# A change to a kernel

A Trainium2 kernel in Tile. Each change is traced through the code before it is run; then its result is given, and at the end why.

## The inputs

From the reference program:

~~~python
D_MODEL = 1024
BATCH = 1
SEQ = 512
DEPTH = 1
CTX_LEN = 256
GRID_W = 64
N_BRANCHES = 2
EPS = 1e-6
F32 = jnp.float32
DN_HEADS = 8
DN_DK = 128
DN_DV = 128
DN_CONV = 5
DN_CHUNK = 64
MLA_HEADS = 8
MLA_Q_RANK = 384
MLA_KV_RANK = 256
MLA_NOPE = 128
MLA_ROPE = 64
MLA_QK_DIM = MLA_NOPE + MLA_ROPE
MLA_V = 128
Q_BLOCK = 128
ROPE_BASE = 10000.0
N_EXPERTS = 16
EC_CAPACITY = 2
EXPERT_FF = 1408
DN_QKV_DIM = 2 * DN_HEADS * DN_DK + DN_HEADS * DN_DV
OFF_Z = DN_QKV_DIM
OFF_ALPHA = OFF_Z + DN_HEADS * DN_DV
OFF_BETA = OFF_ALPHA + 2 * DN_HEADS
OFF_CQ = OFF_BETA + 2 * DN_HEADS
OFF_CKV = OFF_CQ + MLA_Q_RANK
OFF_KROPE = OFF_CKV + MLA_KV_RANK
OFF_GATE = OFF_KROPE + MLA_ROPE
D_IN = OFF_GATE + N_BRANCHES * D_MODEL
IN_OFFSETS = (OFF_Z, OFF_ALPHA, OFF_BETA, OFF_CQ, OFF_CKV, OFF_KROPE, OFF_GATE)
kernel_name = "hybrid_deltanet_mla_ec_moe_dit_block"
_drawn_inputs = setup_inputs
def setup_inputs(seed: int = 0) -> dict:
    key = jax.random.key(seed)
    ks = jax.random.split(key, 26)
    d = D_MODEL
    nrm = lambda k, shape, scale: jax.random.normal(k, shape, F32) * scale
    gain = lambda k, n: 1.0 + 0.02 * jax.random.normal(k, (DEPTH, n), F32)
    dt = jnp.exp(jax.random.uniform(ks[10], (DEPTH, 2, DN_HEADS), F32, math.log(1e-3), math.log(1e-1)))
    return {
        'x': nrm(ks[0], (BATCH, SEQ, d), 1.0),
        'c': nrm(ks[1], (BATCH, d), 1.0),
        'ctx': nrm(ks[2], (BATCH, CTX_LEN, d), 1.0),
        'c_ctx': nrm(ks[3], (d,), 1.0),
        'ada_w': nrm(ks[4], (DEPTH, d, 6 * d), d ** -0.5),
        'ada_b': nrm(ks[5], (DEPTH, 6 * d), 0.02),
        'norm1_g': gain(ks[6], d),
        'norm2_g': gain(ks[7], d),
        'w_in': nrm(ks[8], (DEPTH, d, D_IN), d ** -0.5),
        'conv_w': nrm(ks[9], (DEPTH, DN_CONV, DN_QKV_DIM), DN_CONV ** -0.5),
        'a_log': jnp.log(jax.random.uniform(ks[11], (DEPTH, 2, DN_HEADS), F32, 1.0, 16.0)),
        'dt_bias': dt + jnp.log(-jnp.expm1(-dt)),
        'dn_norm_g': gain(ks[12], DN_DV),
        'w_out_a': nrm(ks[13], (DEPTH, DN_HEADS * DN_DV, d), (DN_HEADS * DN_DV) ** -0.5),
        'q_a_norm_g': gain(ks[14], MLA_Q_RANK),
        'w_uq': nrm(ks[15], (DEPTH, MLA_Q_RANK, MLA_HEADS * MLA_QK_DIM), MLA_Q_RANK ** -0.5),
        'kv_a_norm_g': gain(ks[16], MLA_KV_RANK),
        'w_ukv': nrm(ks[17], (DEPTH, MLA_KV_RANK, MLA_HEADS * (MLA_NOPE + MLA_V)), MLA_KV_RANK ** -0.5),
        'q_norm_g': gain(ks[18], MLA_QK_DIM),
        'k_norm_g': gain(ks[19], MLA_QK_DIM),
        'w_out_b': nrm(ks[20], (DEPTH, MLA_HEADS * MLA_V, d), (MLA_HEADS * MLA_V) ** -0.5),
        'w_o': nrm(ks[21], (DEPTH, d, d), d ** -0.5),
        'router_w': nrm(ks[22], (DEPTH, d, N_EXPERTS), d ** -0.5),
        'w_gate': nrm(ks[23], (DEPTH, N_EXPERTS, d, EXPERT_FF), d ** -0.5),
        'w_up': nrm(ks[24], (DEPTH, N_EXPERTS, d, EXPERT_FF), d ** -0.5),
        'w_down': nrm(ks[25], (DEPTH, N_EXPERTS, EXPERT_FF, d), EXPERT_FF ** -0.5),
    }
def setup_inputs(seed=0):
    import zlib
    import numpy as np
    out = dict(_drawn_inputs(seed))
    spreads = {}
    factors = {'norm1_g': 3.512,
     'norm2_g': 2.926,
     'dn_norm_g': 4.648,
     'q_a_norm_g': 8.0,
     'kv_a_norm_g': 8.0,
     'q_norm_g': 8.0,
     'k_norm_g': 8.0}
    for name, (base, spread) in spreads.items():
        noise = np.random.default_rng([zlib.crc32(name.encode()), seed]).standard_normal(out[name].shape)
        drawn = base * np.exp(spread * noise) if base else spread * noise
        out[name] = jnp.asarray(drawn.astype(out[name].dtype))
    for name, factor in factors.items():
        out[name] = (out[name] * factor).astype(out[name].dtype)
    return out
~~~

## The kernel

This version passes the check below. Parts that the changes do not touch are left out, as marked.

~~~python
import math
from contextlib import ExitStack
from itertools import chain
import numpy as np
import concourse.bass as bass
import concourse.tile as tile
from concourse import mybir
from concourse._compat import with_exitstack
F32 = mybir.dt.float32
F32R = mybir.dt.float32r
BF16 = mybir.dt.bfloat16
AF = mybir.ActivationFunctionType
OP = mybir.AluOpType
AX = mybir.AxisListType
PSUM = bass.MemoryType.PSUM
DRAM = bass.MemoryType.DRAM
P = 128
D = 1024
KT = 8
SEQ = 512
CTX = 256
TOK = SEQ + CTX
NH = 8
EPS = 1e-6
RANK_Q = 384
RANK_KV = 256
ROPE = 64
QKD = 192
NE = 16
CAP = 64
FF = 1408
C_Q, C_K, C_V, C_Z, C_AL, C_CQ, C_CKV, C_KR, C_GT = 0, 1024, 2048, 3072, 4096, 4128, 4512, 4768, 4832
PRM = dict(yh=2, ne=2, me=7, eb=5, xl=4, zr=3.5, ring=(3, 1, 2, 6, 7, 8, 0, 4, 5), d3=3, ma=1, s3=1, r3=1.5, p0=40, h0=41, jc=100, c1=5, c2=1, ql=7, ql2=1, xe='ddap', p2=1, pin=7, qb=1, sl=0, wb=2, da=3, rb=3, mf=0, wv=1, yl=14, ai=4, am=130, ph=112, pp=113, va=110, sc=120, ld=1.22, la=1.0, lm=1.44, cm=1.03, stop=0, seed=None, gc=(0, 0, 4, 16, 16), ch=3, hp=0, rk=20, rz=30, rc=40, rg=25, ra=45, aa=2, lat=1.0, zp=1, gpre=1, ahead=6, rgate=10)
STEP_F = [4, 5, 0, 1, 2, 3]
STEP_B = [5, 4, 3, 2, 1, 0]
_COLS = {}
# ... lines 37 to 39 left out
    parts = [
        ("ident", (p == f)),
        ("nh", np.full((P, 1), -0.5)),
        ("half", np.full((P, 1), 0.5)),
        ("ones", np.ones((P, P))),
        ("nsel16", -1.0 * (p % 32 == np.arange(NE)[None, :])),
# ... lines 46 to 69 left out
CONST = _const_array()
class _Job:
    def __init__(self, gen, after, lock):
        self.gen, self.after, self.need, self.guard = gen, list(after), lock, None
        self.done, self.ready, self.holds = False, 0.0, False
class _Emit:
    def __init__(self):
        self.jobs, self.clock, self.owner = [], 0.0, None
    def add(self, rank, gen, after=(), lock=False):
        j = _Job(gen, after, lock)
        j.rank = rank
        self.jobs.append(j)
        self.jobs.sort(key=lambda x: x.rank)
        return j
# ... lines 84 to 114 left out
    def until(self, *jobs):
        while any(not j.done for j in jobs):
            self.step()
def mm3(nc, out, wh, wl, xh, xl, first, last):
    nc.tensor.matmul(out, wh, xh, start=first, stop=False)
    nc.tensor.matmul(out, wh, xl, start=False, stop=False)
    nc.tensor.matmul(out, wl, xh, start=False, stop=last)
class _Pinned:
    def __init__(self, tc, engine):
        self._tc, self._e = tc, engine
    def __getattr__(self, name):
        f = getattr(self._e, name)
        return lambda *a, **kw: self._tc.keep_in_program_order(f(*a, **kw))
@with_exitstack
def hybrid_block(ctx: ExitStack, tc: tile.TileContext, I, out, dbg=None):
    nc = tc.nc
    dbg = dbg or {}
    def tap(name, ap):
        if name in dbg:
            nc.sync.dma_start(dbg[name], ap)
    def opened(**kw):
        cm = tc.tile_pool(bufs=1, **kw)
        return cm.__enter__(), lambda: cm.__exit__(None, None, None)
    def kept(**kw):
        return ctx.enter_context(tc.tile_pool(bufs=1, **kw))
    LATE = dict(reuse_waits="tile")
    NCST = _COLS["cos"][0]
    cp = kept(name="cp")
    ce, ce_close = opened(name="ce")
    sm_cm = tc.tile_pool(name="sm", bufs=2)
    sm = sm_cm.__enter__()
    dr = kept(name="dr", space=DRAM)
    st_cm = tc.tile_pool(name="st", bufs=2)
    st = st_cm.__enter__()
# ... lines 149 to 152 left out
    def pmm(shape, name):
        return ps.tile(shape, F32, tag="mm", name=name, bufs=2)
    flip = [0]
    def ptr(shape, name):
        flip[0] ^= 1
        return ps.tile(shape, F32, tag=f"t{flip[0]}", name=name)
    def pdn(shape, name):
        return psd.tile(shape, F32, tag="dn", name=name, bufs=4)
    CUT = [0, _COLS["half"][1], _COLS["iota"][1], NCST]
    csts = [pool.tile([P, b - a], F32, name=f"cst{i}") for i, (pool, a, b) in enumerate(zip((cp, cp, ce), CUT, CUT[1:]))]
    nc.sync.dma_start(csts[0], I["cst"][:, 0:CUT[1]])
    def K(n):
        a, b = _COLS[n]
        i = sum(a >= c for c in CUT[1:])
        return csts[i][:, a - CUT[i]:b - CUT[i]]
    ident = K("ident")
    ya_d = [dr.tile([2 * P, SEQ], F32, name=f"ya_d{p}") for p in range(4)]
    yb_d = [dr.tile([2 * P, SEQ], F32, name=f"yb_d{p}") for p in range(4)]
    ma_d = dr.tile([D, SEQ], F32, name="ma_d")
    cq_d = dr.tile([RANK_Q, SEQ], F32, name="cq_d")
    ckv_d = dr.tile([RANK_KV, TOK], F32, name="ckv_d")
    gt_d = dr.tile([2 * D, SEQ], F32, name="gt_d")
    mod_d = dr.tile([2, D], F32, name="mod_d")
    def rsqrt(out_ap, in_ap, scale):
        nc.gpsimd.tensor_scalar(out_ap, in_ap, scale, EPS, op0=OP.mult, op1=OP.add)
        nh = K("nh")
        for _ in range(len(out_ap.shape) - 2):
            nh = nh.unsqueeze(2)
        nc.gpsimd.tensor_tensor(out_ap, out_ap, nh.to_broadcast(list(out_ap.shape)), op=OP.pow)
    cl = ce.tile([P, KT, 32], F32, name="cl")
# ... lines 183 to 186 left out
    abw = gp.tile([P, KT, 96], F32, name="abw")
    alv = gp.tile([P, 2, 16], F32, name="alv")
    vw, vw_close = opened(name="vw")
    vr, vr_close = opened(name="vr")
    VR = vr.tile([P, 2, P], F32, name="VR")
    xn = []
    for t in range(6):
        xt = vw.tile([P, D], F32, name=f"xt{t}")
        src = I["x"][0, t * P:(t + 1) * P, :] if t < 4 else I["ctx"][0, (t - 4) * P:(t - 3) * P, :]
        nc.sync.dma_start(xt, src)
        xn.append(xt)
    row = 0
    VOFF = {}
# ... lines 200 to 210 left out
    ss0 = vr.tile([P, 6], F32, name="ss0")
    junk0 = st.tile([P, D], BF16, tag="whi", name="junk0")
    XT = vr.tile([P, KT, TOK], F32, name="XT")
    VT = cp.tile([P, row], F32, name="VT")
    CW = ce.tile([P, 120], F32, name="CW")
    V = lambda n: VT[:, VOFF[n][0]:VOFF[n][1]]
    CWv = CW.rearrange("p (t f) -> p t f", t=5)
    mods = {}
    def ada(q, raw_tile, banks, ahead):
        raws, pa = [], []
        def load(n):
            for k in range(len(raws), min(KT, n)):
                raw = raw_tile(f"aw{q}_{k}")
                nc.sync.dma_start(raw, I["ada_w"][0, k * P:(k + 1) * P, q * D:(q + 1) * D])
                raws.append(raw)
        for k0 in (0, 4):
# ... lines 227 to 241 left out
        r = cp.tile([P, KT, 2], F32, name=f"mod{q}")
        b0 = VOFF["ada_b"][0] + q * KT
        for k0 in (0, 4):
# ... lines 245 to 251 left out
        yield 0.9, 1, None if q in (2, 5) else "-"
        if q in (2, 5):
            pr = banks([KT, P], f"pr{q}")
            rc = ce.tile([P, KT], F32, name=f"rc{q}")
            nc.vector.tensor_copy(rc, r[:, :, 0])
            nc.tensor.transpose(pr, rc, ident)
            rr = ce.tile([KT, P], F32, name=f"rr{q}")
# ... lines 259 to 261 left out
    def load_split(src, kt, m, name, lo_eng=None, tiles=None):
        raw, wh, wl = tiles or (st.tile([P, kt, m], F32, tag="raw", name=f"raw_{name}", **RAW),
                                st.tile([P, kt, m], F32R, tag="whi", name=f"wh_{name}", **WB),
                                st.tile([P, kt, m], F32R, tag="wlo", name=f"wl_{name}", **WB))
        issued[name] = nc.sync.dma_start(raw, src).ins
        nc.scalar.activation(wh, raw, AF.Copy)
        (lo_eng or nc.gpsimd).tensor_sub(wl, raw, wh.bitcast(F32))
        return wh, wl
    em = _Emit()
    em.tc = tc
    NB = 4
    TE, SE, VE, GP = (_Pinned(tc, e) for e in (nc.tensor, nc.scalar, nc.vector, nc.gpsimd))
    HT = [hp.tile([P, 2, 2, 2, SEQ], F32R, tag=f"h{i}", name=f"ht{i}") for i in range(2)]
    HT = [HT[i // 2][:, i % 2] for i in range(NB)]
    HC = hq.tile([P, 3, 2, 2, CTX], F32R, tag="V", name="hc0")
    HC = [HC[:, i] for i in range(3)] + [hq.tile([P, 2, 2, CTX], F32R, tag="QN", name="hc1")]
    hx = lambda k, l: HT[k // 2][:, k % 2, l]
    hc = lambda k, l: HC[k // 2][:, k % 2, l]
    SEG = ((slice(0, 512), 0), (slice(512, TOK), 1))
    md = ce.tile([P, NB, 2, 2, 2], F32, name="md")
    gs1 = ce.tile([P, NB, 2, 2], F32, name="gs1")
    FIRST = (("k0", C_K), ("q0", C_Q), ("v0", C_V), ("k1", C_K + P))
    first = {}
    aq, raws = [], []
    def load_block(i):
        a = vr.tile([P, 2, KT, 2 * P], F32, tag="aq", name=f"aq{i}", bufs=3)
        for l in (1, 0):
            nc.sync.dma_start(a[:, l], I["ada_w"][0, :, l * D + i * 256:l * D + i * 256 + 256].rearrange("(k p) c -> p k c", p=P))
        aq.append(a)
    def load_first(j):
        nm, c0 = FIRST[j]
        raw = st.tile([P, KT, P], F32, tag="raw", name=f"raw_{nm}")
        nc.sync.dma_start(raw, w_in[:, :, c0:c0 + P])
        raws.append(raw)
    def split_first(j):
        nm, _ = FIRST[j]
        if j < 2:
            w = [st.tile([P, KT, P], F32R, tag=("whi", "wlo")[l], name=f"wf{j}{l}") for l in range(2)]
        else:
            w = [vw.tile([P, KT, P], F32R, tag=f"xt{2 * j - 2 + l}", name=f"wf{j}{l}") for l in range(2)]
        SE.activation(w[0], raws[j], AF.Copy)
        GP.tensor_sub(w[1], raws[j], w[0].bitcast(F32))
        first[nm] = (w, pdn([P, 512], f"pl_{nm}"))
    def vectors():
        pt = ptr([P, 2, P], "ptv")
        TE.transpose(pt[:, 0, :row], VR[:row, 0, :], ident[:row, :row])
        TE.transpose(pt[:, 1, :120], VR[:120, 1, :], ident[:120, :120])
        VE.tensor_copy(VT, pt[:, 0, :row])
        VE.tensor_copy(CW, pt[:, 1, :120])
        SE.activation(cl[:, :, 0:2].rearrange("p k m -> p m k"),
                      VT[:, 0:16].rearrange("p (m k) -> p m k", k=KT), AF.Silu)
    def norm(t):
        SE.activation(junk0, xn[t], AF.Square, accum_out=ss0[:, t:t + 1])
        rsqrt(ss0[:, t:t + 1], ss0[:, t:t + 1], 1.0 / D)
        VE.tensor_scalar(xn[t], xn[t], ss0[:, t:t + 1], None, op0=OP.mult)
    def tokens(k):
        pl = (pmm if k in (4, 5) else pdn)([P, 512], f"pl{k}")
        for t in range(4):
            TE.transpose(pl[:, t * P:(t + 1) * P], xn[t][:, k * P:(k + 1) * P], ident)
        if k < 4:
            VE.tensor_copy(XT[:, k, 0:512], pl)
        else:
            SE.activation(XT[:, k, 0:512], pl, AF.Copy)
    def tokens_ctx(k):
        pc = ptr([P, 256], f"pcx{k}")
        for t in range(2):
            TE.transpose(pc[:, t * P:(t + 1) * P], xn[4 + t][:, k * P:(k + 1) * P], ident)
        SE.activation(XT[:, k, 512:], pc, AF.Copy)
    def modulate(i):
        pa = pmm([P, 512], f"pa{i}")
        for l in (1, 0):
            for k0 in (0, 4):
                for g in range(4):
                    TE.matmul(pa[32 * g:32 * g + 32, l * 256:l * 256 + 256], cl[:, k0 + g, :],
                              aq[i][:, l, k0 + g], start=(k0 == 0), stop=(k0 == 4))
        m = vw.tile([P, 512], F32, tag="ms", name=f"ms{i}", bufs=2)
        SE.activation(m, pa, AF.Copy)
        yield
        pc = ptr([P, 4, P], f"pc{i}")
        for k in range(4):
            TE.transpose(pc[:, k], m[:, k * P:(k + 1) * P], ident)
        VE.tensor_reduce(md[:, i].rearrange("p l k j -> p (l k) j"),
                         pc.rearrange("p k (g j) -> p k j g", g=4)[:, :, 0:2], axis=AX.X, op=OP.add)
        b0 = VOFF["ada_b"][0]
        ab_ = VT[:, b0:b0 + 2 * KT].rearrange("p (l k) -> p l k", l=2)[:, :, 2 * i:2 * i + 2]
        VE.tensor_add(md[:, i], md[:, i], ab_.unsqueeze(3).to_broadcast([P, 2, 2, 2]))
        VE.scalar_tensor_tensor(gs1[:, i], md[:, i, 1], 1.0,
                                V("norm1_g")[:, 2 * i:2 * i + 2].unsqueeze(2).to_broadcast([P, 2, 2]),
                                op0=OP.add, op1=OP.mult)
        yield
        for sl, j in SEG:
            if j:
                yield
            for kk in range(2):
                k, h = 2 * i + kk, (HC if j else HT)[i][:, kk]
                if j == 0:
                    ys[kk] = vw.tile([P, TOK], F32, tag=f"xt{kk}", name=f"hm{k}")
                y = ys[kk]
                SE.activation(h[:, 0], XT[:, k, sl], AF.Identity, bias=md[:, i, 0, kk, j:j + 1],
                              scale=gs1[:, i, kk, j:j + 1])
                VE.tensor_scalar(y[:, sl], XT[:, k, sl], gs1[:, i, kk, j:j + 1], md[:, i, 0, kk, j:j + 1],
                                 op0=OP.mult, op1=OP.add)
                (GP if j else VE).tensor_sub(h[:, 1], y[:, sl], h[:, 0].bitcast(F32))
        yield
    ys = {}
    def begin(i, *names):
        for nm in names:
            w, pl = first[nm]
            for q, l in ((0, 0), (0, 1), (1, 0)):
                for k in (2 * i, 2 * i + 1):
                    TE.matmul(pl, w[q][:, k], hx(k, l), start=(k + q + l == 0), stop=(k == KT - 1 and q == 1))
    load_block(0)
    load_first(0)
    load_first(1)
    load_block(1)
    load_first(2)
    load_block(2)
    load_first(3)
    load_block(3)
    nc.sync.dma_start(abw[:, :, 0:32], w_in[:, :, C_AL:C_AL + 32])
    nc.sync.dma_start(abw[:, :, 32:96], w_in[:, :, C_KR:C_KR + 64])
    nc.sync.dma_start(alv[:, 0], I["a_log"].rearrange("o a b -> o (a b)").to_broadcast([P, 16]))
    nc.sync.dma_start(alv[:, 1], I["dt_bias"].rearrange("o a b -> o (a b)").to_broadcast([P, 16]))
    for i in (1, 2):
        nc.sync.dma_start(csts[i], I["cst"][:, CUT[i]:CUT[i + 1]])
    m = [modulate(i) for i in range(NB)]
    for t in range(4):
        norm(t)
    vectors()
    tokens(0)
    norm(4)
    tokens(1)
    norm(5)
    for k in range(2, KT):
        tokens(k)
    for k in range(2):
        tokens_ctx(k)
    next(m[0])
    split_first(0)
    next(m[0])
    next(m[0])
    split_first(1)
    split_first(2)
    next(m[1])
    next(m[1])
    begin(0, "k0", "q0")
    next(m[1])
    begin(0, "v0")
    begin(1, "k0", "q0", "v0")
    for k in range(2, KT):
        tokens_ctx(k)
    next(m[0])
    split_first(3)
    next(m[2])
    next(m[2])
    begin(0, "k1")
    next(m[2])
    next(m[1])
    begin(2, "k0", "q0")
    next(m[3])
    begin(2, "v0")
    next(m[3])
    begin(1, "k1")
    next(m[3])
    next(m[2])
    begin(2, "k1")
    begin(3, "k0", "q0", "v0", "k1")
    next(m[3])
    vr_close()
    abh = st.tile([P, KT, 96], F32R, tag="whi", name="abh")
    abl = st.tile([P, KT, 96], F32R, tag="wlo", name="abl")
# ... lines 433 to 441 left out
        pc = pmm([P, 256], f"pc_{name}") if ctx_ else None
# ... lines 443 to 455 left out
    ab = st.tile([P, 6, 96], F32, name="ab", bufs=1)
    beta = st.tile(G3, F32, name="beta", bufs=1)
    gg = st.tile(G3, F32, name="gg", bufs=1)
    eg = st.tile(G3, F32, name="eg", bufs=1)
    neg = st.tile(G3, F32, name="neg", bufs=1)
    aT = st.tile(G3, F32, name="aT", bufs=1)
    dss = st.tile(G3, F32, name="dss", bufs=1)
    def gates():
        pl, pc = yield from proj(0, 96, "ab", True, (abh, abl))
        abT = gp.tile([96, TOK], F32, name="abT")
# ... lines 466 to 474 left out
        xg = gp.tile(G3, F32, name="xg")
        e = gp.tile(G3, F32, name="e")
        u = gp.tile(G3, F32, name="u")
        lnu = gp.tile(G3, F32, name="lnu")
# ... lines 479 to 487 left out
        z0 = gp.tile(G3, F32, name="z0")
# ... lines 489 to 504 left out
        dsc = gp.tile(G3, F32, name="dsc")
# ... lines 506 to 519 left out
    junk = st.tile([P, QKD], BF16, name="junk", bufs=1)
    def conv(pl, pc, ft, y, name):
        n_ = TOK if pc is not None else SEQ
        x = cx.tile([P, TOK], F32, tag="cx", name=f"cx_{name}", bufs=3)
        w = lambda j: CWv[:, j, ft:ft + 1]
        segs = [(pl, 0, SEQ)] + ([(pc, SEQ, CTX)] if pc is not None else [])
        for src, o, n in segs:
            nc.scalar.activation(x[:, o:o + n], src, AF.Copy)
        for src, o, n in segs:
# ... lines 529 to 534 left out
    def to_tokens(y, nt, name):
        for t0 in range(0, nt, 4):
            n = min(4, nt - t0)
            p_ = ptr([P, 4, P], f"ptn_{name}{t0}")
            for t in range(n):
                nc.tensor.transpose(p_[:, t], y[:, (t0 + t) * P:(t0 + t + 1) * P], ident)
            yield p_, t0, n
    def power(out_ap, in_ap, which):
        c = K(which)
        for _ in range(len(out_ap.shape) - 2):
            c = c.unsqueeze(2)
        nc.gpsimd.tensor_tensor(out_ap, in_ap, c.to_broadcast(list(out_ap.shape)), op=OP.pow)
    QK, QV, Z = {}, {}, {}
    NK, SK, RQ = {}, {}, {}
    def pair_tiles(p):
        if p in QK:
            return
        pool = dp if p % 2 else dq
        QK[p] = pool.tile([P, 2, 2, TOK], F32, tag="qk", name=f"qk{p}")
        QV[p] = pool.tile([P, 2, SEQ + TOK], F32, tag="qv", name=f"qv{p}")
        NK[p] = sm.tile([P, 6, 2], F32, tag="nk", name=f"nk{p}")
        SK[p] = sm.tile([P, 6, 2], F32, tag="sk", name=f"sk{p}")
        RQ[p] = sm.tile([P, 4, 2], F32, tag="rq_", name=f"rq_{p}")
# ... lines 558 to 562 left out
        pl, pc = yield from proj(C_K + h * P, P, f"k{h}", True)
# ... lines 564 to 586 left out
    def head_v(h):
        p, a = divmod(h, 2)
        pair_tiles(p)
        y = cx.tile([P, TOK], F32, tag="cy", name=f"cy{h}", bufs=1)
        pl, pc = yield from proj(C_V + h * P, P, f"v{h}", True)
        conv(pl, pc, 16 + h, y, f"v{h}")
        yield 0, 8, "-"
        vt = QV[p][:, a, 512:].rearrange("p (t d) -> p t d", d=P)
        for p_, t0, m in to_tokens(y, 6, f"v{h}"):
            nc.vector.tensor_mul(vt[:, t0:t0 + m], p_[:, :m],
                                 SK[p][:, t0:t0 + m, a:a + 1].to_broadcast([P, m, P]))
        yield 0.7, 1, None
    def head_z(h):
        p, a = divmod(h, 2)
        Z[h] = dp.tile([P, SEQ], F32, tag="z", name=f"z{h}", bufs=2)
        pl, _ = yield from proj(C_Z + h * P, P, f"z{h}")
        nc.scalar.activation(Z[h], pl, AF.Silu)
        yield 0, 1, "-"
    def spill(c0, dst, i, nm, ctx_=False):
        pl, pc = yield from proj(c0 + i * P, P, f"{nm}{i}", ctx_)
        f = cx.tile([P, TOK], F32, tag="cx", name=f"f{nm}{i}", bufs=3) if ctx_ or not late else \
            late[0].tile([P, SEQ], F32, tag="f", name=f"f{nm}{i}", bufs=4)
        nc.scalar.activation(f[:, :SEQ], pl, AF.Copy)
        if ctx_:
            nc.scalar.activation(f[:, SEQ:], pc, AF.Copy)
        nc.sync.dma_start(dst[i * P:(i + 1) * P, :], f[:, :TOK if ctx_ else SEQ])
        yield 0, 1, "-"
    late, DN, held = [], {}, []
    def prepare(p):
        qk, qv = QK[p], QV[p]
        if p < 3:
            W = kv.tile([P, 24, P], F32, tag="V", name=f"W{p}")
            A = kv.tile([P, 16, P], F32, tag="A", name=f"A{p}")
            A = [A[:, 0:8], A[:, 8:16]]
        else:
            W = hq.tile([P, 24, P], F32, tag="V", name=f"W{p}")
            A = [hq.tile([P, 8, P], F32, tag="QN", name=f"A{p}0"),
                 late[0].tile([P, 8, P], F32, tag="A", name=f"A{p}1")]
# ... lines 625 to 628 left out
        ik = sm.tile([P, 6, 2], F32, tag="ik", name=f"ik{p}")
        bp = sm.tile([P, 6, 2, 2], F32, tag="bp", name=f"bp{p}")
        dsp = sm.tile([P, 6, 2], F32, tag="dsp", name=f"dsp{p}")
# ... lines 632 to 636 left out
        def decay(t):
            lat = t < 4
            GH = pdn([P, 4, P], f"GH{p}{t}")
# ... lines 640 to 644 left out
            Dm = kv.tile([P, 4, P], F32, tag="D", name=f"D{p}{t}", bufs=2)
# ... lines 646 to 654 left out
        def use(t, GH, Dm):
# ... lines 656 to 666 left out
            if lat:
                Dp = dp.tile([P, 2, P], F32, tag="Dp", name=f"Dp{p}{t}")
# ... lines 669 to 682 left out
    def inverse(p):
        W, A, bp, _ = DN[p]
        inv = dp.tile([P, 3, 32, 32], F32, tag="inv", name=f"inv{p}")
        E = kv.tile([P, 24, 64], F32, tag="E", name=f"E{p}")
# ... lines 687 to 694 left out
        for j in range(31):
            n = 31 - j
            tmp = dp.tile([P, 272], F32, tag="tmp", name=f"tmp{p}{j}", bufs=2)
# ... lines 698 to 703 left out
        VX = inv[:, 0].rearrange("p i m -> p (i m)").rearrange("p (m i) -> p m i", i=32)
        XR = inv[:, 1].rearrange("p i m -> p (i m)").rearrange("p (m i) -> p m i", i=32)
# ... lines 706 to 758 left out
        lo, hi = slice(0, 64), slice(64, 128)
        def first(m0):
            pY = pdn([P, 8, 64], f"pY2{p}{m0}")
            for m in range(m0, m0 + 8):
                dirn = (m // 2) % 2
                rhs = W[lo, m, lo] if dirn else E[lo, m, :]
                nc.tensor.matmul(pY[hi, m - m0], W[lo, m, hi], rhs, start=True, stop=True)
            nc.scalar.activation(Y2[hi, m0:m0 + 8], pY[hi], AF.Copy, scale=-1.0)
# ... lines 767 to 789 left out
        if p == 3:
            A1 = dp.tile([P, 8, P], F32, tag="inv", name="A31")
# ... lines 792 to 794 left out
    def scan(p, zjobs):
# ... lines 796 to 801 left out
        O = dp.tile([P, 4, 2, P], F32, tag="O", name=f"O{p}")
        S = [None, None]
        T = lambda tag, nm, bufs=2: dp.tile([P, 2, P], F32, tag=tag, name=nm, bufs=bufs)
# ... lines 805 to 875 left out
        r = sm.tile([P, 4, 2], F32, name=f"ro{p}", tag="ro")
# ... lines 877 to 885 left out
        while not all(j.done for j in zjobs):
# ... lines 887 to 896 left out
    def add_heads(p, after=()):
        A_jobs[p] = []
        for h in (2 * p, 2 * p + 1):
            for f in (head_k, head_q, head_v):
                j = em.add(PRM['rk'] + p, f(h), after=list(after) + seq[-PRM['ch']:len(seq) - PRM['ch'] + 1], lock=True)
                seq.append(j)
                A_jobs[p].append(j)
# ... lines 904 to 910 left out
    ones_b = cp.tile([P, 2, P], BF16, name="ones_b")
# ... lines 912 to 916 left out
    def raw4(n):
        rot[0] += 1
        return st.tile([P, D], F32, tag=("raw", "whi", "wlo")[rot[0] % 3], name=n)
# ... lines 920 to 932 left out
    def add_ada(qs, rank, after):
        for q in qs:
            aj.append(em.add(rank, ada(q, raw4, pmm, PRM['ahead']), after=after + aj[-1:], lock=True))
            aj[-1].guard = lambda: held
# ... lines 937 to 948 left out
    cqs = ml.tile([P, 3, 2, SEQ], F32R, name="cqs")
    ckvs = ml.tile([P, 2, 2, TOK], F32R, name="ckvs")
    trig = kv.tile([P, 2, 4, ROPE], F32, tag="D", name="trig", bufs=2)
    vecs = kv.tile([P, 4 * P], F32, tag="D", name="vecs", bufs=2)
    gq, gk, mq, rkv, sspe, rkv2 = (vecs[:, a:b] for a, b in zip((0, 192, 384, 388, 394, 400), (192, 384, 388, 394, 400, 406)))
    ke = kv.tile([P, 2048], F32, tag="A", name="ke")
# ... lines 955 to 957 left out
    def rope(eng, x, tmp, rep, outs):
        s5 = sinT.rearrange("p t (a b f) -> p t a b f", a=2, b=2)
        x6 = x.rearrange("p t h (a b f) -> p t h a b f", a=2, b=2)
        t6 = tmp.rearrange("p t h (a b f) -> p t h a b f", a=2, b=2)
        for b in range(2):
            for a_ in range(2):
                eng.tensor_mul(t6[:, :, :, a_, b], x6[:, :, :, a_, 1 - b],
                               s5[:, :, a_, b].unsqueeze(2).to_broadcast([P, 4, rep, 16]))
        eng.tensor_mul(x, x, cosT.unsqueeze(2).to_broadcast([P, 4, rep, ROPE]))
        for o in outs:
            eng.tensor_add(o, x, tmp)
    w_uq = I["w_uq"][0].rearrange("(k p) c -> p k c", p=P)
    w_ukv = I["w_ukv"][0].rearrange("(k p) c -> p k c", p=P)
    WQ, WKV = {}, {}
    def load_wq(p):
        WQ[p] = early[0] if p == 1 else (at if p % 2 else ml).tile([P, 2, 3, 384], F32R, tag="u", name=f"wq{p}")
        for k0, n in ((0, 2), (2, 1)):
            raw = st.tile([P, n, 384], F32, tag="raw", name=f"wqr{p}{k0}")
            nc.sync.dma_start(raw, w_uq[:, k0:k0 + n, p * 384:(p + 1) * 384])
            nc.scalar.activation(WQ[p][:, 0, k0:k0 + n], raw, AF.Copy)
            nc.gpsimd.tensor_sub(WQ[p][:, 1, k0:k0 + n], raw, WQ[p][:, 0, k0:k0 + n].bitcast(F32))
    def load_wkv(p):
        WKV[p] = load_split(w_ukv[:, :, p * 512:(p + 1) * 512], 2, 512, f"ukv{p}")
        held.append(p)
    def compressed():
        rawq = ml.tile([P, 2304], F32, tag="u", name="crawq")[:, 0:1536].rearrange("p (k t) -> p k t", k=3)
        rawk = kv.tile([P, 2, TOK], F32, tag="E", name="crawk")
        sq = ke[:, 0:1536]
        U = kv.tile([P, 24, P], F32, tag="V", name="U_").rearrange("p a t -> p (a t)")
# ... lines 987 to 1000 left out
        for nm, raw, sq, n, nt, dst, gn, sums in (("q", rawq, sq.rearrange("p (k t) -> p k t", k=3), 3, 4, cqs, "q_a_norm_g", mq),
# ... lines 1002 to 1023 left out
            yield 0.6, 0.5 if nm == "q" else 2.5, None
    def split_evac(src, hi, lo):
        nc.scalar.activation(hi, src, AF.Copy)
        nc.vector.tensor_sub(lo, src, hi.bitcast(F32))
    hold = []
    QN_, KN_, VT_, RK_, U_, RQN = {}, {}, {}, {}, {}, {}
    HD, PM = {}, {}
    def prep_q(p):
# ... lines 1032 to 1034 left out
        W_ = WQ[p]
        qn = qno if p % 2 else kv.tile([P, 4, 2, QKD], F32, tag="E", name=f"qn{p}")
        rq = sm.tile([P, 2, 4, 2], F32, tag="rq", name=f"rq{p}")
# ... lines 1038 to 1051 left out
        U = pool.tile([P, 2304], F32, tag="u", name=f"U{p}")
# ... lines 1053 to 1058 left out
    def prep_kv(p):
# ... lines 1060 to 1063 left out
        Vt = (hq if p % 2 else kv).tile([P, 6, 2, 2, P], F32R, tag="V", name=f"V{p}")
        rk = sm.tile([P, 6, 2], F32, tag="rk", name=f"rk{p}")
# ... lines 1066 to 1085 left out
        rkn = sm.tile([P, 6, 2], F32, tag="rkn", name=f"rkn{p}")
# ... lines 1087 to 1091 left out
    def prep_head(h):
# ... lines 1093 to 1096 left out
        if not HD:
            hold.append(hp.tile([P, 4096], F32R, tag="h0", name="kq"))
        kq = hold[0]
        QN = (at if h % 2 else hq).tile([P, 2, SEQ], F32R, tag="QN", name=f"QN{h}")
        QA = kq[:, 3072 + h % 2 * 512:3584 + h % 2 * 512]
        if h % 2:
            KN = at.tile([P, 2, TOK], F32R, tag="KN", name=f"KN{h}")
            KA = at.tile([P, TOK], F32R, tag="KA", name=f"KA{h}")
            KL = at.tile([64, TOK], F32R, tag="KL", name=f"KL{h}")
        else:
            KN, KA, KL = kq[:, 0:1536].rearrange("p (l t) -> p l t", l=2), kq[:, 1536:2304], kq[0:64, 2304:3072]
# ... lines 1108 to 1135 left out
    def scores(h):
        QN, QA, KN, KA, KL = HD[h]
        Pm = early[1][h] if h < 2 else at.tile([P, 4, TOK], F32, tag="Pm", name=f"Pm{h}", bufs=2)
        for t in range(4):
            q_ = slice(t * P, (t + 1) * P)
            mx = sm.tile([P, 4], F32, tag="mx", name=f"mx{h}{t}", bufs=4)
            s_ = pss.tile([P, 2, 512], F32, tag="S", name=f"pS{h}{t}", bufs=2)
# ... lines 1143 to 1159 left out
    def values(h):
        p, a = divmod(h, 2)
        Pm, Vt = PM[h], VT_[p]
        po = ps.tile([P, SEQ], F32, tag="t1", name=f"po{h}")
        prev = None
        for kt_ in range(7):
            if kt_ < 6:
                p_ = ps.tile([P, SEQ], F32, tag="t0", name=f"pPT{h}{kt_}")
                for t in range(4):
                    nc.tensor.transpose(p_[:, t * P:(t + 1) * P], Pm[:, t, kt_ * P:(kt_ + 1) * P], ident)
                PT = at.tile([P, 2, SEQ], F32R, tag="PT", name=f"PT{h}{kt_}", bufs=2) if h or kt_ > 1 else early[2][kt_]
# ... lines 1171 to 1183 left out
    def add_pair(p):
        prev = [jh[2 * p - 3]] if p > 1 else [jc]
        jq[p] = em.add(PRM['pp'] if p else PRM['p0'], prep_q(p), after=prev)
        jkv[p] = em.add(PRM['pp'] if p else PRM['p0'], prep_kv(p), after=prev + ([jv[2 * p - 3]] if p > 1 else []))
    def add_prep(h):
        p = h // 2
        jh[h] = em.add(PRM['ph'] if h else PRM['h0'], prep_head(h), after=[jq[p], jkv[p]] + ([js[h - 2]] if h > 1 else []) +
                       ([jh[h - 1]] if h % 2 else []), lock=True)
    def add_att(h):
        js[h] = em.add(PRM['sc'], scores(h), after=[jh[h]] + ([js[h - 1]] if h else []) + ([jv[h - 2]] if h > 1 else []))
        jv[h] = em.add(PRM['va'], values(h), after=[js[h]] + ([jv[h - 1]] if h else []))
    add_pair(0)
    em.until(*zj[3])
    odd = hp.tile([P, 4096], F32, tag="h1", name="odd")
# ... lines 1198 to 1204 left out
    at, at_close = opened(name="at", **LATE)
    early = [at.tile([P, 2, 3, 384], F32R, tag="u", name="wq1"),
             [at.tile([P, 4, TOK], F32, tag="Pm", name=f"Pm{h}", bufs=2) for h in range(2)],
             [at.tile([P, 2, SEQ], F32R, tag="PT", name=f"PT0{k}", bufs=2) for k in range(2)]]
# ... lines 1209 to 1224 left out
    def load_y(tiles, src, nm):
        for k in range(4):
            raw = st.tile([P, 2, SEQ], F32, tag="raw", name=f"yraw{nm}{k}", **RAW)
            nc.sync.dma_start(raw, src[k].rearrange("(k p) t -> p k t", p=P))
            y = tiles[k]
            nc.scalar.activation(y[:, :, 0], raw, AF.Copy)
            (nc.gpsimd if k % 2 or nm == "b" else nc.vector).tensor_sub(y[:, :, 1], raw, y[:, :, 0].bitcast(F32))
            yield 0, PRM["yl"] if nm == "b" else 1, None
    def gates_of(i, nm, dt):
        if i:
            gm = room[0].tile([P, 3, SEQ], F32, tag=("yo", "hd")[dt // PRM["yh"] % 2], name=f"gr{nm}{dt}", bufs=2)
            gr = gm[:, 0]
        else:
            if not gra:
                gra.append(hq.tile([P, 2, SEQ], F32, tag="QN", name="gra"))
# ... lines 1240 to 1247 left out
    QB = (nc.scalar, nc.sync, nc.gpsimd)[PRM["qb"]]
# ... lines 1249 to 1257 left out
        pa = pmm([P, SEQ], f"pm{nm}{dt}")
# ... lines 1259 to 1264 left out
    def out_a(Y):
        for dt in range(KT):
            if dt >= PRM["eb"] and room and len(early_b) < PRM['ne']:
                early_b.append(gates_of(1, "b", len(early_b)))
            gr, _ = gates_of(0, "a", dt)
            pa = yield from branch(0, "a", Y, dt, gr)
            nc.vector.tensor_mul(gr, pa, gr)
            nc.sync.dma_start(ma_d[dt * P:(dt + 1) * P, :], gr)
            yield 0, 0, None
    Ya = [ya.tile([P, 2, 2, SEQ], F32R, name=f"Ya{k}") for k in range(4)]
# ... lines 1275 to 1288 left out
    st_cm = tc.tile_pool(name="st3", bufs=2, **LATE)
    st = st_cm.__enter__()
    RAW["bufs"] = PRM["rb"]
    WB["bufs"] = PRM["wb"]
    Yb = [b.tile([P, 4, 2, SEQ], F32R, tag="big", name=f"Yb{i}") for i, b in enumerate((big, bg1))]
# ... lines 1294 to 1299 left out
    xm = [xp.tile([P, D], F32, name=f"xm{t}") for t in range(4)]
    m5 = xp.tile([P, 512], F32, name="m5")
    mo, mo_close = opened(name="mo", side="right", **LATE)
    MG = mo.tile([P, KT, 2, SEQ], F32R, name="MG")
    mod2 = mo.tile([P, D], F32, name="mod2")
    gr_p, gr_close = opened(name="grq", side="right", **LATE)
    rw = gr_p.tile([P, KT, NE], F32, name="rw")
    rwz = gr_p.tile([P, KT, 32], F32, name="rwz")
    rb = gr_p.tile([P, NE, KT], F32, name="rb")
    rs = gr_p.tile([P, NE], F32, name="rs")
    def late_loads():
        nc.scalar.dma_start(mod2, mod_d[0:1, :].to_broadcast([P, D]))
        for t in range(4):
            nc.scalar.dma_start(xm[t], I["x"][0, t * P:(t + 1) * P, :])
        for h in range(2):
            nc.scalar.dma_start(m5[64 * h:64 * h + 64], mod_d[1:2, h * 512:(h + 1) * 512].to_broadcast([64, 512]))
# ... lines 1316 to 1329 left out
    def load_wo(n, W_):
        for k in range(0, KT, 2):
            raw = st.tile([P, 2, 512], F32, tag="raw", name=f"woraw{n}{k}", **RAW)
            issued[f"woraw{n}{k}"] = nc.sync.dma_start(raw, I["w_o"][0, k * P:(k + 2) * P, n * 512:(n + 1) * 512].rearrange("(k p) t -> p k t", p=P)).ins
            if PRM['mf']:
                nc.gpsimd.tensor_mul(raw, raw, mod2[:, n * 512:(n + 1) * 512].unsqueeze(1).to_broadcast([P, 2, 512]))
            w2 = W_[k // 2]
            nc.scalar.activation(w2[:, :, 0], raw, AF.Copy)
            (nc.gpsimd if k % 4 else nc.vector).tensor_sub(w2[:, :, 1], raw, w2[:, :, 0].bitcast(F32))
            yield 0, 3, None
    WO0 = wx.tile([P, KT, 2, 512], F32R, tag="wx", name="WO0")
    WO = {0: [WO0[:, 2 * k:2 * k + 2] for k in range(4)]}
# ... lines 1342 to 1344 left out
    WO1 = [b.tile([P, 4, 2, 512], F32R, tag="big", name=f"WO1{i}") for i, b in enumerate((big, bg1))]
# ... lines 1346 to 1348 left out
    gs2 = xp.tile([P, KT], F32, name="gs2")
# ... lines 1350 to 1358 left out
    lb = xp.tile([P, NE], F32, name="lb")
    nc.vector.tensor_copy(lb, plb)
    nc.vector.tensor_mul(rwz[:, :, 0:NE], rw, gs2.unsqueeze(2).to_broadcast([P, KT, NE]))
    r2 = xp.tile([P, 5], F32, name="r2")
    m8 = xp.tile([NE, 8], F32, name="m8")
    m1 = xp.tile([P, 4], F32, name="m1")
    s1 = xp.tile([P, 4], F32, name="s1")
    nlg = xp.tile([P, 4, NE], F32, name="nlg")
    aff = xp.tile([P, 4, NE], F32, name="aff")
    slot = xp.tile([P, 4, NE], F32, name="slot")
    psr, psr_close = opened(name="psr", space=PSUM, **LATE)
    pa = psr.tile([NE, SEQ], F32, name="paT")
    cand = ex.tile([NE, CAP + 2 * P], F32, tag="og", name="cand")
    ident_b = xp.tile([NE, NE], BF16, name="ident_b")
    nc.vector.tensor_copy(ident_b, ident[:NE, :NE])
    def top(src, work, dst):
        for r in range(CAP // 8):
            best = dst[:, 8 * r:8 * r + 8] if dst is not None else m8
            nc.vector.max(best, src)
            if r < CAP // 8 - 1:
                nc.vector.match_replace(work, best, src, -1.0)
            src = work
    for n in range(2):
        if n:
            X2 = wx.tile([P, 4, 2, D], F32R, tag="wx", name="X2")
        for t in range(4):
            for c0, w in ((0, 256), (256, 256)) if n and t == 3 else ((0, 512),):
# ... lines 1386 to 1393 left out
                else:
                    tm = gr_p.tile([P, 512], F32, tag="gr", name=f"tm{n}{t}{c0}", bufs=2)
# ... lines 1396 to 1399 left out
            xT = gr_p.tile([P, KT, P], F32, tag="xT", name=f"xT{t}", bufs=2)
            x_ = gr_p.tile([P, D], F32, tag="x2", name=f"x2{t}")
# ... lines 1402 to 1418 left out
            zq = gr_p.tile([P, P], F32, tag="zq", name=f"zq{t}", bufs=2)
# ... lines 1420 to 1436 left out
            elif PRM["xe"][t] == "p":
                xn = gr_p.tile([P, D], F32, tag="x2", name=f"xn{t}")
                nc.gpsimd.tensor_scalar(xn, xm[t], r2[:, ts_], None, op0=OP.mult)
                nc.gpsimd.tensor_sub(X2[:, t, 1], xn, X2[:, t, 0].bitcast(F32))
            elif PRM["xe"][t] == "a":
                xn = gr_p.tile([P, D], F32, tag="x2", name=f"xn{t}")
# ... lines 1443 to 1456 left out
    GE = 4
    GW = GE * CAP
    XE = big.tile([P, 2, KT, GW], F32, tag="big", name="XE")
    OH = rp.tile([P, 4, GE, CAP], F32R, name="OH")
# ... lines 1461 to 1463 left out
    ge = ex.tile([NE, 2, SEQ], BF16, tag="og", name="ge")
# ... lines 1465 to 1470 left out
    mk = xp.tile([P, 2, 4, NE], BF16, name="mk")
# ... lines 1472 to 1484 left out
    ps3 = ctx.enter_context(tc.tile_pool(name="ps3", bufs=1, space=PSUM, reuse_waits="tile"))
    pe = lambda shape, tag, name, bufs=2: ps3.tile(shape, F32, tag=tag, name=name, bufs=bufs)
# ... lines 1487 to 1491 left out
        for k0 in (0, 2, 4, 6) if g else (2, 0, 4, 6):
# ... lines 1493 to 1505 left out
    ring0 = {k: k[0].tile([P, 3072], F32, tag=k[1], name=f"ring_{k[1]}") for k in ring}
    ring = [ring[i] for i in PRM["ring"]]
    npc = [0]
    def piece(m, name):
        slot_ = ring[npc[0] % len(ring)]
        npc[0] += 1
        w = ring0.pop(slot_, None)
        if w is None:
            w = slot_[0].tile([P, 3072], F32, tag=slot_[1], name=name)
        return w.rearrange("p (k f) -> p k f", k=3) if m == D else w[:, :2 * FF].rearrange("p (k f) -> p k f", k=2)
    halves = {}
    for k, tag in ((0, "hd"), (1, "hd"), (6, "yo"), (7, "yo")):
        halves[k] = ex.tile([P, FF], F32, tag=tag, name=f"w_gate0_{k}", bufs=2)
# ... lines 1519 to 1521 left out
    FA = 768
    ga = chain.from_iterable(gather(g) for g in range(4))
    GSTEP = {(0, "w_gate", 2): 2, (0, "w_gate", 4): 2}
    GSTEP.update({(e, "w_gate", k0): 1 for e in (1, 2, 4, 5, 8, 9) for k0 in (0, 4)})
    CH = ((0, 320), (320, 448))
    ys_ = []
    for e in range(NE):
        pg = [pe([P, 448], "g", f"pg{e}{c}") for c in range(2)]
        pu = [pe([P, 448], "u", f"pu{e}{c}") for c in range(2)]
        for nm, dst in (("w_gate", pg), ("w_up", pu)):
# ... lines 1532 to 1550 left out
        og = ex.tile([P, 4, 2, CAP], F32, tag="og", name=f"og{e}")
# ... lines 1552 to 1557 left out
        yo = ex.tile([P, 3, 512], F32R, tag="yo", name=f"yo{e}", bufs=2)
        oT = yo[:, 2].rearrange("p (t s) -> p t s", t=4)
        nc.vector.tensor_scalar(oT, p_, 0.0, None, op0=OP.is_gt)
        gs = ex.tile([P, 1], F32, tag="gs", name=f"gs{e}", bufs=2)
        nc.vector.reduce_sum(gs, p_.rearrange("p t s -> p (t s)"), axis=AX.X)
        hh = ex.tile([P, 2, FA], F32, tag="hd", name=f"hd{e}", bufs=2)
# ... lines 1564 to 1612 left out
_INS = ["x", "c", "ctx", "c_ctx", "ada_w", "ada_b", "norm1_g", "norm2_g", "w_in", "conv_w", "a_log", "dt_bias",
        "dn_norm_g", "w_out_a", "q_a_norm_g", "w_uq", "kv_a_norm_g", "w_ukv", "q_norm_g", "k_norm_g", "w_out_b",
        "w_o", "router_w", "w_gate", "w_up", "w_down"]
def kernel(**inputs):
# ... lines 1617 to 1622 left out
    for n, a in given.items():
        arrays[f"in_{n}_dram"] = a
        aps[n] = nc.dram_tensor(f"in_{n}_dram", a.shape, mybir.dt.from_np(a.dtype), kind="ExternalInput").ap()
    out = nc.dram_tensor("out_0_dram", (1, SEQ, D), F32, kind="ExternalOutput").ap()
# ... lines 1627 to 1631 left out
~~~

## The check

Each version is built for the chip and then run in the instruction-level simulator with its race detector on. The run must end, and the outputs must be finite and agree with the reference within bounds. A version can fail by a data race, a semaphore race, a deadlock, NaN or inf, wrong values, a read of memory that it has not written, or a refusal by the build. The simulator fills memory that was never written with NaN and refuses most reads of bytes that still belong to an earlier tile. Tile gives a tile its slot at its first write; tiles of one tag take their slots in the order in which the code first writes them, while other ready work may be reordered; a deadlock over slots is found when the kernel is built. The race detector takes semaphore waits and drains, with what follows from them, as order. Queue order serves between TensorE's matmuls and transposes, except in the row-tile case below; on another engine it does not order a compute instruction's write after an earlier compute instruction's read, whatever the distance. It also counts as data races, when nothing orders them, two engines on one PSUM bank and 32-partition quadrant, reads included; two matmuls from different row tiles of one tiling mode into one bank and quadrant; and two Pool instructions in which different Q7 cores both read or both write the same 16 partitions, the cores being counted from each operand's start partition. A wait on an engine's compute instruction covers its earlier compute instructions. Most reads of SBUF or PSUM bytes last written under another tensor's name are refused, padding included.

## Change 1, to the kernel above

~~~diff
--- before.py
+++ after.py
@@ -190,10 +190,9 @@
     vr, vr_close = opened(name="vr")
     VR = vr.tile([P, 2, P], F32, name="VR")
     xn = []
-    for t in range(6):
+    for t in range(4):
         xt = vw.tile([P, D], F32, name=f"xt{t}")
-        src = I["x"][0, t * P:(t + 1) * P, :] if t < 4 else I["ctx"][0, (t - 4) * P:(t - 3) * P, :]
-        nc.sync.dma_start(xt, src)
+        nc.sync.dma_start(xt, I["x"][0, t * P:(t + 1) * P, :])
         xn.append(xt)
     row = 0
     VOFF = {}
@@ -283,25 +282,32 @@
     FIRST = (("k0", C_K), ("q0", C_Q), ("v0", C_V), ("k1", C_K + P))
     first = {}
     aq, raws = [], []
-    def load_block(i):
-        a = vr.tile([P, 2, KT, 2 * P], F32, tag="aq", name=f"aq{i}", bufs=3)
-        for l in (1, 0):
-            nc.sync.dma_start(a[:, l], I["ada_w"][0, :, l * D + i * 256:l * D + i * 256 + 256].rearrange("(k p) c -> p k c", p=P))
-        aq.append(a)
+    def load_block(i, parts=(1, 0)):
+        if len(aq) == i:
+            aq.append(vr.tile([P, 2, KT, 2 * P], F32, tag="aq", name=f"aq{i}", bufs=3))
+        for l in parts:
+            nc.sync.dma_start(aq[i][:, l], I["ada_w"][0, :, l * D + i * 256:l * D + i * 256 + 256].rearrange("(k p) c -> p k c", p=P))
+    def load_ctx():
+        a = vr.tile([P, 2, KT, 2 * P], F32, tag="aq", name="xctx", bufs=3).rearrange("p l k c -> p (l k c)")
+        for t in range(2):
+            xn.append(a[:, t * D:(t + 1) * D])
+            nc.sync.dma_start(xn[4 + t], I["ctx"][0, t * P:(t + 1) * P, :])
     def load_first(j):
         nm, c0 = FIRST[j]
         raw = st.tile([P, KT, P], F32, tag="raw", name=f"raw_{nm}")
         nc.sync.dma_start(raw, w_in[:, :, c0:c0 + P])
         raws.append(raw)
-    def split_first(j):
+    def split_hi(j):
         nm, _ = FIRST[j]
         if j < 2:
             w = [st.tile([P, KT, P], F32R, tag=("whi", "wlo")[l], name=f"wf{j}{l}") for l in range(2)]
         else:
             w = [vw.tile([P, KT, P], F32R, tag=f"xt{2 * j - 2 + l}", name=f"wf{j}{l}") for l in range(2)]
         SE.activation(w[0], raws[j], AF.Copy)
-        GP.tensor_sub(w[1], raws[j], w[0].bitcast(F32))
         first[nm] = (w, pdn([P, 512], f"pl_{nm}"))
+    def split_lo(j):
+        w = first[FIRST[j][0]][0]
+        VE.tensor_sub(w[1], raws[j], w[0].bitcast(F32))
     def vectors():
         pt = ptr([P, 2, P], "ptv")
         TE.transpose(pt[:, 0, :row], VR[:row, 0, :], ident[:row, :row])
@@ -327,19 +333,19 @@
         for t in range(2):
             TE.transpose(pc[:, t * P:(t + 1) * P], xn[4 + t][:, k * P:(k + 1) * P], ident)
         SE.activation(XT[:, k, 512:], pc, AF.Copy)
-    def modulate(i):
+    def ada_block(i):
         pa = pmm([P, 512], f"pa{i}")
         for l in (1, 0):
             for k0 in (0, 4):
                 for g in range(4):
                     TE.matmul(pa[32 * g:32 * g + 32, l * 256:l * 256 + 256], cl[:, k0 + g, :],
                               aq[i][:, l, k0 + g], start=(k0 == 0), stop=(k0 == 4))
-        m = vw.tile([P, 512], F32, tag="ms", name=f"ms{i}", bufs=2)
-        SE.activation(m, pa, AF.Copy)
-        yield
+        ms[i] = vw.tile([P, 512], F32, tag="ms", name=f"ms{i}", bufs=2)
+        SE.activation(ms[i], pa, AF.Copy)
+    def columns(i):
         pc = ptr([P, 4, P], f"pc{i}")
         for k in range(4):
-            TE.transpose(pc[:, k], m[:, k * P:(k + 1) * P], ident)
+            TE.transpose(pc[:, k], ms[i][:, k * P:(k + 1) * P], ident)
         VE.tensor_reduce(md[:, i].rearrange("p l k j -> p (l k) j"),
                          pc.rearrange("p k (g j) -> p k j g", g=4)[:, :, 0:2], axis=AX.X, op=OP.add)
         b0 = VOFF["ada_b"][0]
@@ -348,85 +354,86 @@
         VE.scalar_tensor_tensor(gs1[:, i], md[:, i, 1], 1.0,
                                 V("norm1_g")[:, 2 * i:2 * i + 2].unsqueeze(2).to_broadcast([P, 2, 2]),
                                 op0=OP.add, op1=OP.mult)
-        yield
-        for sl, j in SEG:
-            if j:
-                yield
-            for kk in range(2):
-                k, h = 2 * i + kk, (HC if j else HT)[i][:, kk]
-                if j == 0:
-                    ys[kk] = vw.tile([P, TOK], F32, tag=f"xt{kk}", name=f"hm{k}")
-                y = ys[kk]
-                SE.activation(h[:, 0], XT[:, k, sl], AF.Identity, bias=md[:, i, 0, kk, j:j + 1],
-                              scale=gs1[:, i, kk, j:j + 1])
-                VE.tensor_scalar(y[:, sl], XT[:, k, sl], gs1[:, i, kk, j:j + 1], md[:, i, 0, kk, j:j + 1],
-                                 op0=OP.mult, op1=OP.add)
-                (GP if j else VE).tensor_sub(h[:, 1], y[:, sl], h[:, 0].bitcast(F32))
-        yield
-    ys = {}
+    def modulate(i, j):
+        sl = SEG[j][0]
+        for kk in range(2):
+            k, h = 2 * i + kk, (HC if j else HT)[i][:, kk]
+            y = vw.tile([P, SEQ], F32, tag=f"xt{kk}", name=f"hm{k}{j}")[:, :sl.stop - sl.start]
+            SE.activation(h[:, 0], XT[:, k, sl], AF.Identity, bias=md[:, i, 0, kk, j:j + 1],
+                          scale=gs1[:, i, kk, j:j + 1])
+            VE.tensor_scalar(y, XT[:, k, sl], gs1[:, i, kk, j:j + 1], md[:, i, 0, kk, j:j + 1],
+                             op0=OP.mult, op1=OP.add)
+            VE.tensor_sub(h[:, 1], y, h[:, 0].bitcast(F32))
+    ms = {}
     def begin(i, *names):
         for nm in names:
             w, pl = first[nm]
             for q, l in ((0, 0), (0, 1), (1, 0)):
                 for k in (2 * i, 2 * i + 1):
                     TE.matmul(pl, w[q][:, k], hx(k, l), start=(k + q + l == 0), stop=(k == KT - 1 and q == 1))
-    load_block(0)
+    load_block(0, (1,))
     load_first(0)
+    load_block(0, (0,))
     load_first(1)
     load_block(1)
     load_first(2)
     load_block(2)
+    load_block(3)
     load_first(3)
-    load_block(3)
+    load_ctx()
     nc.sync.dma_start(abw[:, :, 0:32], w_in[:, :, C_AL:C_AL + 32])
     nc.sync.dma_start(abw[:, :, 32:96], w_in[:, :, C_KR:C_KR + 64])
     nc.sync.dma_start(alv[:, 0], I["a_log"].rearrange("o a b -> o (a b)").to_broadcast([P, 16]))
     nc.sync.dma_start(alv[:, 1], I["dt_bias"].rearrange("o a b -> o (a b)").to_broadcast([P, 16]))
     for i in (1, 2):
         nc.sync.dma_start(csts[i], I["cst"][:, CUT[i]:CUT[i + 1]])
-    m = [modulate(i) for i in range(NB)]
     for t in range(4):
         norm(t)
     vectors()
-    tokens(0)
+    for k in range(4):
+        tokens(k)
+    split_hi(0)
+    split_lo(0)
+    for k in range(4, KT):
+        tokens(k)
+    ada_block(0)
+    split_hi(1)
+    columns(0)
+    modulate(0, 0)
+    split_lo(1)
+    begin(0, "k0", "q0")
+    ada_block(1)
+    split_hi(2)
+    columns(1)
+    modulate(1, 0)
+    begin(1, "k0", "q0")
+    ada_block(2)
+    split_lo(2)
+    begin(0, "v0")
+    columns(2)
+    modulate(2, 0)
+    begin(1, "v0")
+    ada_block(3)
+    begin(2, "k0")
+    columns(3)
+    modulate(3, 0)
+    begin(2, "q0", "v0")
+    split_hi(3)
+    split_lo(3)
+    begin(3, "k0")
     norm(4)
-    tokens(1)
     norm(5)
-    for k in range(2, KT):
-        tokens(k)
-    for k in range(2):
+    begin(3, "q0", "v0")
+    for k in range(4):
         tokens_ctx(k)
-    next(m[0])
-    split_first(0)
-    next(m[0])
-    next(m[0])
-    split_first(1)
-    split_first(2)
-    next(m[1])
-    next(m[1])
-    begin(0, "k0", "q0")
-    next(m[1])
-    begin(0, "v0")
-    begin(1, "k0", "q0", "v0")
-    for k in range(2, KT):
+    begin(0, "k1")
+    begin(1, "k1")
+    for k in range(4, KT):
         tokens_ctx(k)
-    next(m[0])
-    split_first(3)
-    next(m[2])
-    next(m[2])
-    begin(0, "k1")
-    next(m[2])
-    next(m[1])
-    begin(2, "k0", "q0")
-    next(m[3])
-    begin(2, "v0")
-    next(m[3])
-    begin(1, "k1")
-    next(m[3])
-    next(m[2])
+    for i in range(NB):
+        modulate(i, 1)
     begin(2, "k1")
-    begin(3, "k0", "q0", "v0", "k1")
-    next(m[3])
+    begin(3, "k1")
     vr_close()
     abh = st.tile([P, KT, 96], F32R, tag="whi", name="abh")
     abl = st.tile([P, KT, 96], F32R, tag="wlo", name="abl")
~~~

### Trace

**Step 1. The hunks in order.**
- Input loads: `xn` keeps four `vw` tiles, tags `xt0` to `xt3`. The two context tiles leave `vw`.
- `load_block` gains `parts`. It creates `aq{i}` once and can load its halves separately.
- `load_ctx` is new: tile `xctx`, tag `aq`, bufs 3, flattened, with two slices of D columns appended as `xn[4]` and `xn[5]`.
- `split_first` becomes `split_hi` (ScalarE copy, plus the PSUM tile `pl_*`) and `split_lo` (subtract, moved from Pool to VectorE).
- `modulate` is cut into `ada_block`, `columns` and `modulate(i, j)`. Dict `ms` replaces the generator local and `ys` goes. `hm{k}{j}` is now [P, SEQ] on tags `xt0`/`xt1`, and the context subtract moves from Pool to VectorE.
- DMA order: half of block 0, first 0, other half, first 1, block 1, first 2, blocks 2 and 3, first 3, `load_ctx`, then the rest.
- Compute order: `norm(4)`, `norm(5)` and all `tokens_ctx` move behind most `begin` calls, and the splits and blocks are interleaved anew.

**Step 2. The first four tokens tiles.** `for t in range(4)` writes `xt0` to `xt3` by DMA. `norm(t)` scales each in place and `tokens(k)` reads `xn[0..3]` for k 0 to 7. All eight calls stand before `modulate(0, 0)`, the first writer of a new `xt0` tile, and before `split_hi(2)`, which takes `xt2` (2·2−2+0) and `xt3`. So the old tiles have their last readers before their successors in the code. `split_hi(3)` takes `xt4` and `xt5`, at P·KT·4 = 4096 bytes per partition each; these tags now have no earlier tile.

**Step 3. Context bytes.** `xctx` has 2·8·256 = 4096 columns. The slices are 0:1024 and 1024:2048, both inside it, and each is written whole by its own DMA. `norm(4)` and `norm(5)` read only those slices, and `tokens_ctx` reads columns k·128 to k·128+127 of each, at most 1023. Nothing reads the unwritten half.

**Step 4. Slots of `aq`.** First writes go aq0, aq1, aq2, aq3, xctx over three slots. aq3 needs the slot of aq0, whose last readers are the matmuls of `ada_block(0)`. `xctx` then needs a slot freed by an earlier block: aq1 after `ada_block(1)`, or another one after its own block. Even the earliest candidate, aq0's slot if the DMA could go before aq3, needs `ada_block(0)`; in code order aq3 takes that one. So `xctx` waits at least for the matmuls of `ada_block(1)`.

**Step 5. Slots of `raw`.** The pool `st` has bufs 2. raw_k0 and raw_q0 fill both. raw_v0 needs raw_k0 released, whose readers are `split_hi(0)` and `split_lo(0)`. raw_k1 needs raw_q0 released, by `split_hi(1)` and `split_lo(1)`, or raw_v0 released, later still. `load_ctx` stands behind `load_first(3)` on the sync queue.

**Step 6. Who else lives in `st`?** The unchanged line `junk0 = st.tile([P, D], BF16, tag="whi", name="junk0")` is in the same tag as the first weights. `norm` writes it: `SE.activation(junk0, xn[t], AF.Square, ...)`. The weights of j < 2 are `st.tile([P, KT, P], F32R, tag=("whi", "wlo")[l], ...)`, so wf00 and wf10 are `whi`. With bufs 2 the tag must carry junk0, wf00 and wf10 in that order of first write. Which is released before wf10 is written?

**Step 7. The `whi` slots by hand.**
- `norm(0)`: junk0 takes slot 0. `norm(1)` to `norm(3)` write it again.
- `split_hi(0)`: wf00 takes slot 1.
- `split_hi(1)`: the ScalarE copy into wf10 needs slot 0 or slot 1.
- A tile is released only after all its accessors. The last accessor of junk0 is `norm(5)`. In the earlier order both `norm(4)` and `norm(5)` stood before `split_first(0)`; now they stand after `begin(3, "k0")`.
- The last accessor of wf00 is no earlier than `begin(3, "k0")`.

**Step 8. Can slot 0 be freed first?** wf10 would wait for `norm(5)`. Its activation is issued through `SE`, a `_Pinned` wrapper that calls `keep_in_program_order`, and so is the activation in `split_hi(1)`. In program order the latter comes first, yet it waits for the former. That is a cycle on one engine. Independently of this, `norm(5)` reads xctx, which waits for `ada_block(1)` on TensorE. That block stands behind `begin(0, "k0", "q0")` in the pinned TE order, and that `begin` reads wf10. The second cycle passes through real data.

**Step 9. Can slot 1 be freed first?** wf10 would wait for `begin(3, "k0")`. This matmul is pinned behind `begin(0, "k0", "q0")`, whose q0 part reads `w[0]` = wf10. It also reads `hx(6, l)` and `hx(7, l)`, written by `modulate(3, 0)` through `SE` and `VE` after `split_hi(1)`. This is a cycle too, so neither slot can ever be given to wf10.

**Step 10. Could a hidden line alter this?** Omitted lines near the pools may give defaults in `RAW` and `WB`, but neither `junk0` nor `split_hi` passes them, and the printed `st` pool has `bufs=2`. More tiles of `whi` in an omitted line would only add pressure. A reordering of DMAs on sync does not break step 8 or 9, as both rest on the compute engines.

**Step 11. The other tags, briefly.**
- `wlo` has wf01 and wf11 on two slots before `abl`, so it does not block here.
- `mm` carries pl4, pl5, pa0 to pa3, and each is evacuated before the second one after it.
- `dn` carries pl0 to pl3, pl6, pl7, then pl_k0, pl_q0, pl_v0, pl_k1. The slot comes at the first matmul, so the early `pdn` call in `split_hi(0)` takes nothing, and the token tiles are copied out.

**Step 12. Operands and accumulation.** `VE.tensor_sub(w[1], raws[j], w[0].bitcast(F32))` has SBUF operands that all start at partition 0, legal for VectorE. Each `pl_*` is started by `begin(0, ...)` at k+q+l = 0 and closed by `begin(3, ...)` at k = 7, q = 1, with blocks 0, 1, 2, 3 in order for k0, q0, v0 and k1. `modulate(i, 0)` precedes each `begin(i, ...)`, so its hx values exist. `hm{k}{j}` is written and read over the same width, 512 or 256. No value fault appears.

**Step 13. Weighing.** The blocking fault is the `whi` tag: junk0 is held until `norm(5)`, wf00 at least until `begin(3, "k0")`, and both stand behind the write of wf10 that needs one of their slots. It depends on no timing, and it would be found when the scheduler builds the kernel, before any simulated access. The forecast is a deadlock over slots.

Verdict before the run: it deadlocks (chance of passing: 3 in 100).

### Result

The version deadlocked.

~~~text
DeadlockException: Deadlock detected!
Tile wf10_264 (needed by I-266, InstActivation from kernel.py::127) is waiting for a slot of tag 'whi' of pool 'st' (bufs=2); all of that tag's slots are held by junk0_131, wf00_216.
Tile raw_k1_159 (needed by I-160, InstDMACopy from kernel.py::298) is waiting for a slot of tag 'raw' of pool 'st' (bufs=2); all of that tag's slots are held by raw_q0_146, raw_v0_151.
Tile xctx_161 (needed by I-162, InstDMACopy from kernel.py::294) is waiting for a slot of tag 'aq' of pool 'vr' (bufs=3); all of that tag's slots are held by aq1_148, aq2_153, aq3_156.
If the tiles on a line above must be live at the same time, raise bufs= for their tag or give some of them another tag.
  line 1634, in kernel: with tile.TileContext(nc) as tc:
~~~

## Trying a fix

Steps 6 to 9 found this: wf10_264 waits for a slot of 'whi' held by junk0_131 and wf00_216. The lines for raw_k1 and xctx follow from it. The late context norms need their own scratch tile, so that junk0 ends with norm(3).

~~~diff
--- before.py
+++ after.py
@@ -422,4 +422,5 @@
     split_lo(3)
     begin(3, "k0")
+    junk0 = st.tile([P, D], BF16, tag="whi", name="junk1")
     norm(4)
     norm(5)
~~~

norm looks junk0 up when called, so norm(3) is the last user of the first tile and wf10 can take its slot. junk1 takes the slot of wf10 after begin(3, "q0"), which waits for neither context norm; abh follows. raw_k1 and xctx then get slots after split_lo(1) and ada_block(1). No memory is added. The remaining risk is a fault in the reordered body or left-out lines that the deadlock hid. Chance of passing: 87 in 100.

The patched version passed the check.

The run confirms that ending `junk0` at `norm(3)` cures the deadlock and that the reordered body gives right values; the patched version was not run on a chip. The change stays whole. One overlap is given up: `norm(4)` now writes a `whi` tile whose slot is free only after the q0 matmuls of `begin(3, "q0", "v0")` on TensorE. Tag `ms` of `vw` would be another place, since `columns` reads its tiles earlier.

## Why change 1 failed

A tile keeps its slot until its last accessor, and a new tile of a full tag waits for such a release. When the release of every slot of the tag waits, through pinned order or data, for the new tile's own first write, no order exists and the build stops. In the earlier kernel `norm(4)` and `norm(5)` stood before `split_first(0)`, so the scratch tile was free by the time that `split_first(1)` wrote its weights.

The trace in hindsight. Step 7 decided it, and steps 8 and 9 closed both ways out. Steps 4 and 5 had the slot order behind the other two waits. Step 10 rightly set the left-out lines for `RAW` and `WB` aside, since the message gives bufs=2 for tags `whi` and `raw` of `st`. The failing build left steps 11 and 12 unsettled; the pass of the patched version, which keeps those lines, bears them out, the early `pdn` call included.

To carry over. When a change moves late uses of a scratch tile behind other work, list every tile of its tag in order of first write with its last accessor, and check that at the next tile's first write some slot of the tag is free or can be released by work that does not itself wait, through pinned order, data, slots or anything else, for that write.
